# A change to a kernel

A Trainium2 kernel in raw Bass. Each change is traced through the code before it is run; then its result is given, and at the end why.

## The inputs

From the reference program:

~~~python
D_MODEL = 1024
BATCH = 1
SEQ = 1024
DEPTH = 2
DEC_BATCH = 1
DEC_SEQ = 64
PAST_LEN = 256
CHUNK = 64
Q_BLOCK = 128
N_EVEN = (DEPTH + 1) // 2
N_ODD = DEPTH // 2
HEAD_DIM = 64
H_A = 4
DK_A = HEAD_DIM
DV_A = 2 * HEAD_DIM
H_B = 8
DK_B = HEAD_DIM
H_C = D_MODEL // HEAD_DIM
C_PAST_CHUNKS = 8
C_BAND_PAST = C_PAST_CHUNKS * CHUNK
REL_CLIP = 256
D_FF = 4 * D_MODEL
NORM_EPS = 1e-6
A_QK = H_A * 2 * DK_A
A_V = H_A * DV_A
B_QK = H_B * DK_B
D_IN_EVEN = 2 * A_QK + A_V + 3 * B_QK + H_B
D_MIX = A_V + B_QK
NEG_INF = -1e30
kernel_name = 'hybrid_streaming_encoder_step'
_drawn_inputs = setup_inputs
def setup_inputs(seed: int = 0) -> dict:
    key = jax.random.key(seed)
    ks = jax.random.split(key, 32)
    def nrm(k, shape, scale=1.0):
        return scale * jax.random.normal(k, shape, jnp.float32)
    w_c = min(C_BAND_PAST, PAST_LEN)
    return {
        'x_prompt': nrm(ks[0], (BATCH, SEQ, D_MODEL)),
        'x_sample': nrm(ks[1], (DEC_BATCH, DEC_SEQ, D_MODEL)),
        'cache_a_k': nrm(ks[2], (N_EVEN, DEC_BATCH, PAST_LEN, H_A, 2 * DK_A)),
        'cache_a_v': nrm(ks[3], (N_EVEN, DEC_BATCH, PAST_LEN, H_A, DV_A)),
        'cache_b_k': nrm(ks[4], (N_EVEN, DEC_BATCH, PAST_LEN, H_B, DK_B)),
        'cache_b_v': nrm(ks[5], (N_EVEN, DEC_BATCH, PAST_LEN, H_B, DK_B)),
        'cache_b_logf': jax.nn.log_sigmoid(2.0 + nrm(ks[6], (N_EVEN, DEC_BATCH, PAST_LEN, H_B), 0.5)),
        'cache_c_k': nrm(ks[7], (N_ODD, DEC_BATCH, w_c, H_C, HEAD_DIM)),
        'cache_c_v': nrm(ks[8], (N_ODD, DEC_BATCH, w_c, H_C, HEAD_DIM)),
        'w_in_even': nrm(ks[9], (N_EVEN, D_MODEL, D_IN_EVEN), D_MODEL ** -0.5),
        'b_forget': 2.0 + nrm(ks[10], (N_EVEN, H_B), 0.1),
        'lam_q1': nrm(ks[11], (N_EVEN, DK_A), 0.1),
        'lam_k1': nrm(ks[12], (N_EVEN, DK_A), 0.1),
        'lam_q2': nrm(ks[13], (N_EVEN, DK_A), 0.1),
        'lam_k2': nrm(ks[14], (N_EVEN, DK_A), 0.1),
        'subln_g': 1.0 + nrm(ks[15], (N_EVEN, DV_A), 0.05),
        'w_out_even': nrm(ks[16], (N_EVEN, D_MIX, D_MODEL), D_MIX ** -0.5),
        'w_in_odd': nrm(ks[17], (N_ODD, D_MODEL, 3 * D_MODEL), D_MODEL ** -0.5),
        'rel_bias': nrm(ks[18], (N_ODD, H_C, 2 * REL_CLIP + 1), 0.5),
        'w_out_odd': nrm(ks[19], (N_ODD, D_MODEL, D_MODEL), D_MODEL ** -0.5),
        'g_pre_mix': 1.0 + nrm(ks[20], (DEPTH, D_MODEL), 0.05),
        'g_post_mix': 1.0 + nrm(ks[21], (DEPTH, D_MODEL), 0.05),
        'g_pre_ffn': 1.0 + nrm(ks[22], (DEPTH, D_MODEL), 0.05),
        'g_post_ffn': 1.0 + nrm(ks[23], (DEPTH, D_MODEL), 0.05),
        'w_ffn_up': nrm(ks[24], (DEPTH, D_MODEL, D_FF), D_MODEL ** -0.5),
        'w_ffn_down': nrm(ks[25], (DEPTH, D_FF, D_MODEL), D_FF ** -0.5),
    }
def setup_inputs(seed=0):
    import zlib
    import numpy as np
    out = dict(_drawn_inputs(seed))
    spreads = {}
    factors = {}
    for name, (base, spread) in spreads.items():
        noise = np.random.default_rng([zlib.crc32(name.encode()), seed]).standard_normal(out[name].shape)
        drawn = base * np.exp(spread * noise) if base else spread * noise
        out[name] = __import__('jax').numpy.asarray(drawn.astype(out[name].dtype))
    for name, factor in factors.items():
        out[name] = (out[name] * factor).astype(out[name].dtype)
    return out
~~~

## The kernel

This version passes the check below. Parts that the changes do not touch are left out, as marked.

~~~python
import concourse.bass as bass
from concourse import mybir
from contextlib import ExitStack, contextmanager
P = 128
D_MODEL, D_FF = 1024, 4096
KT_D = D_MODEL // P
N_PROMPT, N_SAMPLE, N_CACHE = 1024, 64, 256
TOK = N_PROMPT + N_SAMPLE
CHUNKS = [(0, 384), (384, 384), (768, 320)]
GROUPS = 8
FF_GROUPS = 8
KCOLS = N_PROMPT + N_CACHE + N_SAMPLE
QCOLS = TOK + 64
C_BAND = 640
SAMPLE = 8
ORDER = [7, 6, 5, 4, 3, 2, 1, SAMPLE, 0]
S_AT = [24, 18, 12, 8, 4, 0, 0, 0, 0]
NEG = -1e30
EPS = 1e-6
# ... lines 20 to 30 left out
    first = SAMPLE if b == SAMPLE else k0 // P
# ... lines 32 to 34 left out
        self.what, self.block, self.m, self.tiles, self.engine = what, block, m, tiles, engine
# ... lines 36 to 58 left out
        u.bank = n % 2
        u.prev = flat[n - 2] if n >= 2 else None
    return slots, flat, count
USES = {k: bank_uses(k) for k in "ABC"}
class Section:
    def __init__(self, kind, layer, reps, per, units=0, att="", g0=0, proj=False, f=0, last=False, nxt=0):
        self.kind, self.layer, self.reps, self.per = kind, layer, reps, per
        self.units = units
        self.att, self.g0, self.proj = att, g0, proj
        self.f, self.last, self.nxt = f, last, nxt
        self.base, self.unit, self.loaded = {}, 0, 0
    def at(self, i, name, k=0):
        v = self.base.get(name, 0) + k
        return v if self.reps == 1 else i * self.per.get(name, 0) + v
# ... lines 73 to 76 left out
STAGE = [0, 1, 2, 0]
def stage_loads(units):
    return {f"ld{s}": 16 * sum(STAGE[u] == s for u in units) for s in range(3)}
def add(*counts):
# ... lines 81 to 86 left out
def make_sections():
# ... lines 88 to 102 left out
    for layer in (0, 1):
# ... lines 104 to 113 left out
        for f, reps in ((0, 1), (1, FF_GROUPS - 2), (FF_GROUPS - 1, 1)):
            last = f == FF_GROUPS - 1
# ... lines 116 to 118 left out
    base, unit, loaded = add(dict(whi=4, wlo=4), quad, {name: 1 for name in FROM_ONE}), 0, 4
    for s in out:
# ... lines 121 to 123 left out
        base = add(base, {name: v * s.reps for name, v in s.per.items()})
# ... lines 125 to 127 left out
def section(kind, layer, last=False):
    return next(s for s in SECTIONS if s.kind == kind and s.layer == layer and (not last or s.last))
NORMS = {0: dict(pre=("pre_mix", 0)), 1: dict(post=("post_mix", 0), pre=("pre_ffn", 0)),
         2: dict(post=("post_ffn", 0), pre=("pre_mix", 1)), 3: dict(post=("post_mix", 1), pre=("pre_ffn", 1)),
         4: dict(post=("post_ffn", 1))}
JOBS = [(n, c, part) for n in range(5) for c in range(3) for part in ("post", "pre") if part in NORMS[n]]
GAINS = [(which, layer) for which in ("pre_mix", "post_mix", "pre_ffn", "post_ffn") for layer in (0, 1)]
# ... lines 135 to 142 stand in the diff
LAST_TICK = 4 * 2 + 6
# ... lines 144 to 149 stand in the diff
    f32, f32r, bf16 = mybir.dt.float32, mybir.dt.float32r, mybir.dt.bfloat16
    ALU, ACT, AX = mybir.AluOpType, mybir.ActivationFunctionType, mybir.AxisListType
    ctx = ExitStack()
    with ctx:
        spot = [-(-nc.sbuf_base // 32) * 32]
        def place(name, offset, shape, dt=f32, size=4):
            for n in shape[1:]:
                size *= n
            assert offset + size <= nc.sbuf_usable_end, (name, offset, size)
            return nc.alloc_sbuf_tensor_at(name, shape, dt, offset=offset), offset + -(-size // 32) * 32
        def own(name, shape, dt=f32, size=4):
            t, spot[0] = place(name, spot[0], shape, dt, size)
            return t
        XH, XL = own("XH", [P, 8 * TOK], f32r), own("XL", [P, 8 * TOK], f32r)
# ... lines 164 to 166 left out
        ident, ones = own("ident", [P, P]), own("ones", [P, P])
        identb, trib = own("identb", [P, P], bf16, 2), own("trib", [P, P], bf16, 2)
        G = own("G", [P, 8 * KT_D])
        subg, bF, nlam = own("subg", [P, 1]), own("bF", [8, 1]), own("nlam", [P, 1])
        halfpow = own("halfpow", [P, 3])
        ST, RS = own("ST", [P, 3]), own("RS", [P, 3])
# ... lines 173 to 175 left out
        r, xb = spot[0], 8 * TOK * 4
        XRES, _ = place("XRES", r, [P, 8 * TOK])
        U, _ = place("U", r, [P, 8 * TOK], f32r)
        ACC, z = place("ACC", r + xb, [P, 8 * TOK])
        QT, z1 = place("QT", z, [P, TOK])
        KT, z1 = place("KT", z1, [P, KCOLS])
# ... lines 182 to 190 stand in the diff
        Kh, a = place("Kh", a, [P, KCOLS], f32r)
        Kl, a = place("Kl", a, [P, KCOLS], f32r)
        V, a = place("V", a, [P, 11, P])
        BIAS, a = place("BIAS", a, [P, 2, KCOLS])
        f0 = a
        PR, a = place("PR", a, [P, 2, 2, N_PROMPT])
        PT, a = place("PT", a, [P, 2, 8, P])
        OT, a = place("OT", a, [P, TOK])
        ON, a = place("ON", a, [P, P])
        assert a <= z
        ZF, f1 = place("ZF", f0, [8, KCOLS])
        FA, f1 = place("FA", f1, [8, KCOLS])
        LF, f1 = place("LF", f1, [8, KCOLS])
        NC, f1 = place("NC", f1, [8, KCOLS])
        ZZ, f1 = place("ZZ", f1, [8, KCOLS])
# ... lines 206 to 210 left out
        x_scr = [nc.dram_tensor(f"x_scr{n}", (P, 8 * TOK), f32).ap() for n in range(3)]
        o_scr = nc.dram_tensor("o_scr", (GROUPS, P, TOK), f32).ap()
# ... lines 213 to 215 left out
        ps = ctx.enter_context(nc.psum_tensor("ps", [P, 8, 512], f32))
        def semaphore(name):
            return ctx.enter_context(nc.semaphore("s_" + name))
        names = ("D evA evD "
# ... lines 220 to 223 left out
                 "ms rs on2 "
                 "ost os0 os1 ohi olo "
                 "uhi um uu").split()
# ... lines 227 to 233 stand in the diff
            if not isinstance(value, int) or value > 0:
                eng.wait_ge(sem[name], value)
        @contextmanager
# ... lines 237 to 242 left out
        def ct(buf, c, k, n=1):
            o, w = CHUNKS[c]
            return buf[:, 8 * o + k * w:8 * o + (k + n) * w]
        def gain(which, k):
            j = KT_D * GAINS.index(which) + k
            return G[:, j:j + 1]
# ... lines 249 to 255 left out
        def transposed(use, bank):
            rows = [P if use.what == "V" and t != SAMPLE + 2 else N_SAMPLE if use.what == "V" else t[1] for t in use.tiles]
            first = use.tiles[0] if use.what == "V" else use.tiles[0][0] // P
            buf = V[:, :, :] if use.what == "V" else PT[:, use.m, :, :]
            full = sum(n == P for n in rows)
            out = []
            if full:
                out.append((buf[:, first:first + full, :].rearrange("p t q -> p (t q)"), bank[:, 0:full * P]))
            if full < len(rows):
                last = use.tiles[-1] if use.what == "V" else first + full
                out.append((buf[0:N_SAMPLE, last, :], bank[0:N_SAMPLE, full * P:(full + 1) * P]))
            return out
        @block.sync
        def _(sp):
            def load_unit(sec, i, k, u, prev):
                n = sec.pick(i, sec.loaded + k, sec.per["wlo"])
                wait(sp, "wlo", sec.pick(i, sec.loaded + k - prev + 1, sec.per["wlo"]))
                sp.dma_start(WS[STAGE[u]][:, :], w_in[n, :, :]).then_inc(sem[f"ld{STAGE[u]}"], 16)
# ... lines 274 to 284 stand in the diff
            sp.wait_ge(sem["rel"], 3)
            sp.dma_start(rel_t.ap(), RB1[:, :]).then_inc(sem["rels"], 16)
            sp.wait_ge(sem["rels"], 16)
            sp.dma_start(toep_scr, bass.AP(rel_t, P - 1, [[768, 16], [-1, P], [1, C_BAND]])).then_inc(sem["toep"], 16)
            for sec in SECTIONS:
                if sec.kind == "T0":
                    wait(sp, "uu", sec.at(None, "uu"))
# ... lines 292 to 363 left out
        def _(pool):
            def lo_unit(sec, i, k, u):
                pool.wait_ge(sem["whi"], sec.pick(i, sec.loaded + k + 1, sec.per["wlo"]))
                pool.tensor_tensor(WL[u][:, :], WS[STAGE[u]][:, :], WH[u][:, :].bitcast(f32), ALU.subtract)\
                    .then_inc(sem["wlo"], 1)
            def norm(n, c, what):
                o, w = CHUNKS[c]
                cols = slice(8 * o, 8 * (o + w))
                if what == "post_load" and n in (2, 4):
                    pool.wait_ge(sem["D"], section("FF", n // 2 - 1, True).at(None, "D", 12 + 8 * (c + 1)))
                    pool.wait_ge(sem[f"xst{c}"], 16 * (n - 1))
                    pool.dma_start(ct(XRES, c, 0, 8), x_scr[n - 2][:, cols]).then_inc(sem[f"xl{c}"], 16)
                elif what in ("post_pow", "pre_pow"):
                    j = JOBS.index((n, c, what[:-4]))
                    pool.wait_ge(sem["st"], j + 1)
                    full = w // P
                    ins = pool.tensor_tensor(RS[:, 0:full], ST[:, 0:full], halfpow[:, 0:full], ALU.pow)
                    if w % P:
                        h = w % P
                        ins = pool.tensor_tensor(RS[0:h, full:full + 1], ST[0:h, full:full + 1], halfpow[0:h, 0:1], ALU.pow)
                    ins.then_inc(sem["pw"], 1)
                elif what == "post_x":
                    j = nth_of(n, c, "post")
                    pool.wait_ge(sem["xs"], j + 1)
                    pool.wait_ge(sem[f"xl{c}"], 16 * (n + 1))
                    pool.tensor_tensor(ct(XRES, c, 5, 3), ct(XRES, c, 5, 3), ct(ACC, c, 5, 3), ALU.add).then_inc(sem["xuP"], 1)
                    pool.wait_ge(sem["xuP"], j + 1)
                    pool.wait_ge(sem["xuD"], j + 1)
                    dst = y_out if n == 4 else x_scr[n - 1]
                    pool.dma_start(dst[:, cols], ct(XRES, c, 0, 8)).then_inc(sem[f"xst{c}"], 16)
                elif what == "pre_lo":
                    j = nth_of(n, c, "pre")
                    pool.wait_ge(sem["hh"], j + 1)
                    pool.tensor_tensor(ct(XL, c, 4, 4), ct(ACC, c, 4, 4), ct(XH, c, 4, 4).bitcast(f32), ALU.subtract)\
                        .then_inc(sem["hlP"], 1)
                    if n in (1, 3):
                        pool.wait_ge(sem["hlP"], j + 1)
                        pool.wait_ge(sem["hlD"], j + 1)
                        pool.memset(ct(ACC, c, 0, 8), 0.0).then_inc(sem["az"], 1)
# ... lines 403 to 421 stand in the diff
                        if s >= 6:
                            lo_unit(sec, None, s - 6, s - 6)
                        if sec.layer == 1:
                            norm_at(2, NORM_ON + s)
                elif sec.kind == "ATT":
                    if sec.g0 % GROUPS == 0:
                        norms_over(pool, sec)
                        pool.memset(Qh[:, TOK:QCOLS].bitcast(f32), 0.0).then_inc(sem["pad"], 1)
                        pool.memset(Ql[:, TOK:QCOLS].bitcast(f32), 0.0).then_inc(sem["pad"], 1)
                    with runs(pool, sec) as i:
# ... lines 432 to 443 left out
                        if not sec.proj:
                            lo_unit(sec, i, 0, 3)
                            for o in range(8):
                                pool.wait_ge(sem["ohi"], sec.at(i, "ohi", o + 1))
                                src = (QT, VT)[o % 2] if o < 7 else OT
                                for c, (t0, w) in enumerate(CHUNKS):
                                    ins = pool.tensor_tensor(ct(XL, c, o), src[:, t0:t0 + w], ct(XH, c, o).bitcast(f32), ALU.subtract)
                                ins.then_inc(sem["olo"], 1)
                elif sec.kind == "OUT":
                    n = 1 + 2 * sec.layer
                    pool.wait_ge(sem["D"], sec.at(None, "D", 1))
                    for c, (t0, w) in enumerate(CHUNKS):
                        if n == 3:
                            pool.wait_ge(sem[f"xst{c}"], 32)
# ... lines 458 to 463 stand in the diff
                else:
                    with runs(pool, sec) as i:
                        for t in range(12):
                            if t >= 8:
                                lo_unit(sec, i, t - 8, t - 8)
# ... lines 469 to 474 stand in the diff
                                norm_at(2 + 2 * sec.layer, t - 3)
                    if sec.last and sec.layer == 1:
                        for tick in range(NORM_ON, LAST_TICK + 1):
                            norm_at(4, tick)
        @block.scalar
        def _(act):
            def hi_unit(sec, i, k, u, uses, release):
                st = STAGE[u]
                act.wait_ge(sem[f"ld{st}"], sec.at(i, f"ld{st}", 16 * uses))
                wait(act, "D", release)
# ... lines 485 to 513 stand in the diff
                if u == 0:
                    act.activation(QT[:, t0:t0 + w], bank[:, 0:w], ACT.Copy, scale=0.125).then_inc(sem["evA"], 1)
                elif u == 1 and c < 2:
                    act.copy(KT[:, t0:t0 + w], bank[:, 0:w]).then_inc(sem["evA"], 1)
                elif u == 1:
                    act.copy(KT[:, t0:N_PROMPT], bank[:, 0:N_PROMPT - t0])
                    act.copy(KT[:, N_PROMPT + N_CACHE:], bank[:, N_PROMPT - t0:w]).then_inc(sem["evA"], 1)
                else:
                    act.copy(VT[:, t0:t0 + w], bank[:, 0:w]).then_inc(sem["evA"], 1)
            first = Section("START", 0, 1, {})
            act.nop().then_inc(sem["xA"], 1)
            for u in range(3):
# ... lines 526 to 534 stand in the diff
            act.copy(RB1[:, 0:383], RB0[:, 512:513].to_broadcast([16, 383])).then_inc(sem["rel"], 1)
            act.wait_ge(sem["const"], 96)
            act.wait_ge(sem["rels"], 16)
            for sec in SECTIONS:
                if sec.kind == "T0":
# ... lines 540 to 545 stand in the diff
                            norm_at(2, NORM_ON + s)
                    if sec.layer == 0:
                        for c, (t0, w) in enumerate(CHUNKS):
                            act.wait_ge(sem["D"], 10 + c)
                            act.activation(ZF[:, t0:t0 + w], ps[0:8, (9 + c) % 2, 0:w], ACT.Identity, bias=bF[:, 0:1])\
                                .then_inc(sem["evA"], 1)
# ... lines 552 to 554 left out
                        act.activation(FA[:, 0:TOK], FA[:, 0:TOK], ACT.Exp, scale=-1.0).then_inc(sem["fexp"], 1)
                        act.wait_ge(sem["fexp"], 1)
                        act.activation(FA[:, 0:TOK], FA[:, 0:TOK], ACT.Ln, bias=1.0).then_inc(sem["flog"], 1)
                elif sec.kind == "ATT":
# ... lines 559 to 562 left out
                    with runs(act, sec) as i:
                        def empty(use):
# ... lines 565 to 574 left out
                            for dst, src in transposed(use, bank):
                                ins = act.copy(dst, src)
# ... lines 577 to 594 left out
                        def output_hi(o):
# ... lines 596 to 600 left out
                            src = (QT, VT)[o % 2] if o < 7 else OT
                            for c, (t0, w) in enumerate(CHUNKS):
                                ins = act.copy(ct(XH, c, o), src[:, t0:t0 + w])
                            ins.then_inc(sem["ohi"], 1)
                        wait(act, "S", sec.at(i, "S"))
                        act.wait_ge(sem["evA"], sec.at(i, "evA"))
# ... lines 607 to 611 left out
                        for s in range(11):
# ... lines 613 to 629 left out
                            if sec.proj and s < 9:
                                empty_dense(s)
                                if s >= 6:
                                    hi_unit(sec, i, s - 6, s - 6, 1, sec.at(i, "D", s + 1))
                            if not sec.proj and 1 <= s < 8:
                                output_hi(s - 1)
                        if not sec.proj:
                            output_hi(7)
                elif sec.kind == "OUT":
                    for t in range(24):
                        q, c, u = t // 12, t % 12 // 4, t % 4
# ... lines 641 to 646 stand in the diff
                        norm_at(1 + 2 * sec.layer, t - 15)
                else:
                    with runs(act, sec) as i:
                        for t in range(12):
                            c, u = t // 4, t % 4
                            w = CHUNKS[c][1]
# ... lines 653 to 655 left out
                            act.activation(TU[:, t % 2, 0:w], ps[:, t % 6, 0:w], ACT.Relu).then_inc(sem["evA"], 1)
                            act.wait_ge(sem["evA"], sec.at(i, "evA", t + 1))
                            if sec.f == 0:
                                act.wait_ge(sem[f"xst{c}"], 16 * (1 + 2 * sec.layer))
                            act.activation(ct(U, c, u), TU[:, t % 2, 0:w], ACT.Square).then_inc(sem["uhi"], 1)
                            if c == 2:
                                hi_unit(sec, i, u, u, 2 if u == 3 else 1, sec.at(i, "D", t + 1))
# ... lines 663 to 669 stand in the diff
                            if sec.last:
                                norm_at(2 + 2 * sec.layer, t - 3)
                    if sec.last and sec.layer == 1:
                        for tick in range(NORM_ON, LAST_TICK + 1):
                            norm_at(4, tick)
        @block.vector
        def _(dve):
            def norm(n, c, what):
                part, step = what.split("_")
                w = CHUNKS[c][1]
# ... lines 680 to 698 stand in the diff
                    for q in range(full + (h > 0)):
                        v = P if q < full else h
                        ins = dve.tensor_scalar(DG[0:v, q * P:q * P + v], ident[0:v, 0:v], RS[0:v, q:q + 1], None, ALU.mult)
                    ins.then_inc(sem["dg"], 1)
                elif step in ("x", "h"):
                    src = ACC if step == "x" else XRES
                    dve.wait_ge(sem["rb"], j + 1)
                    if step == "h" and n:
                        dve.wait_ge(sem["xuP"], nth_of(n, c, "post") + 1)
# ... lines 708 to 714 stand in the diff
                        ins.then_inc(sem["xs"], 1)
                        dve.wait_ge(sem["xs"], nth_of(n, c, "post") + 1)
                        dve.wait_ge(sem[f"xl{c}"], 16 * (n + 1))
                        dve.tensor_tensor(ct(XRES, c, 0, 5), ct(XRES, c, 0, 5), ct(ACC, c, 0, 5), ALU.add).then_inc(sem["xuD"], 1)
                elif step == "lo":
                    dve.wait_ge(sem["hh"], nth_of(n, c, "pre") + 1)
                    dve.tensor_tensor(ct(XL, c, 0, 4), ct(ACC, c, 0, 4), ct(XH, c, 0, 4).bitcast(f32), ALU.subtract)\
                        .then_inc(sem["hlD"], 1)
            def norm_at(n, tick):
                for c, what in norm_pieces("dve", n, tick):
                    norm(n, c, what)
            for name in ("ttr", "xD"):
# ... lines 727 to 735 stand in the diff
                    for k in range(2):
                        dve.tensor_tensor_reduce(out=LQ[:, 2 * k, :], in0=LQ[:, 2 * k, :], in1=LQ[:, 2 * k + 1, :],
                                                 scale=1.0, scalar=0.0, op0=ALU.mult, op1=ALU.add,
                                                 accum_out=LP[:, k:k + 1]).then_inc(sem["lamdot"], 1)
                    dve.wait_ge(sem["evA"], 12)
                    dve.scalar_tensor_tensor(out=FA[:, 0:TOK], in0=ZF[:, 0:TOK], scalar=-1.0, in1=ZF[:, 0:TOK],
                                             op0=ALU.mult, op1=ALU.max).then_inc(sem["fabs"], 1)
# ... lines 743 to 746 left out
                    dve.tensor_scalar(nlam[:, :], nlam[:, :], -LAM_INIT, None, ALU.add).then_inc(sem["lam"], 1)
                    dve.wait_ge(sem["flog"], 1)
                    for t0, t1, to in ((0, N_PROMPT, 0), (N_PROMPT, TOK, N_PROMPT + N_CACHE)):
# ... lines 750 to 759 left out
                elif sec.kind == "ATT":
# ... lines 761 to 765 left out
                    with runs(dve, sec) as i:
# ... lines 767 to 769 left out
                            dve.wait_ge(sem["S"], sec.at(i, "S", 2 * s + m + 1))
# ... lines 771 to 777 left out
                        def set_free(s):
                            if s < 2:
                                wait(dve, "xpe", sec.at(i, "xpe"))
                            else:
                                last = [use for use in USES[kind][1] if use.what == "T" and use.block == ORDER[s - 2]][-1]
                                dve.wait_ge(sem["xpe"], sec.at(i, "xpe", last.n + 1))
                        def empty(use, s):
                            dve.wait_ge(sem["xpe"], sec.at(i, "xpe", use.n + 1))
                            bank = ps[:, 6 + use.bank, :]
                            if use.what != "PV":
                                for dst, src in transposed(use, bank):
                                    ins = dve.tensor_copy(dst, src)
                                ins.then_inc(sem["xD"], 1)
# ... lines 791 to 793 left out
                            if kind != "A":
                                dve.tensor_scalar(ON[:, 0:64], bank[:, 0:64], RI[:, q:q + 1], None, ALU.mult)
                                dve.tensor_scalar(ON[:, 64:P], bank[:, 64:P], RI[:, q + 1:q + 2], None, ALU.mult).then_inc(sem["xD"], 1)
# ... lines 797 to 803 stand in the diff
                            dve.wait_ge(sem["ex"], sec.at(i, "ex", 2 * s + 2))
                            dve.reciprocal(RI[:, q:q + 2], L[:, q:q + 2]).then_inc(sem["ri"], 1)
                            if kind == "A":
                                dve.wait_ge(sem["ri"], sec.at(i, "ri", s + 1))
                                dve.scalar_tensor_tensor(out=CS[:, s % 2:s % 2 + 1], in0=L[:, q:q + 1], scalar=RI[:, q + 1:q + 2],
                                                         in1=nlam[:, 0:1], op0=ALU.mult, op1=ALU.mult).then_inc(sem["cs"], 1)
                                dve.wait_ge(sem["cs"], sec.at(i, "cs", s + 1))
                                dve.scalar_tensor_tensor(out=PR[:, s % 2, 0, 0:n], in0=PR[:, s % 2, 1, 0:n], scalar=CS[:, s % 2:s % 2 + 1],
                                                         in1=PR[:, s % 2, 0, 0:n], op0=ALU.mult, op1=ALU.add).then_inc(sem["comb"], 1)
                        def normed(k):
                            dve.wait_ge(sem["rs"], sec.at(i, "rs", k + 1))
                            dve.tensor_scalar(ON[:, :], ON[:, :], RSO[:, k % 2:k % 2 + 1], None, ALU.mult).then_inc(sem["on2"], 1)
                        dve.wait_ge(sem["qkhi"], sec.at(i, "qkhi", 1))
                        dve.tensor_tensor(Ql[:, 0:TOK], QT[:, :], Qh[:, 0:TOK].bitcast(f32), ALU.subtract).then_inc(sem["qklo"], 1)
# ... lines 818 to 820 left out
                        if kind == "C":
                            for m in range(2):
                                dve.memset(BIAS[0:64, m, C_BAND - 64:C_BAND], NEG)
                                ins = dve.memset(BIAS[64:P, m, 0:64], NEG)
# ... lines 825 to 850 left out
                elif sec.kind == "FF":
                    with runs(dve, sec) as i:
# ... lines 853 to 855 left out
                            dve.wait_ge(sem["evA"], sec.at(i, "evA", t + 1))
# ... lines 857 to 863 left out
                        for t in range(12):
                            c, u = t // 4, t % 4
                            w = CHUNKS[c][1]
                            for v in (2 * t, 2 * t + 1):
                                dve.wait_ge(sem["D"], sec.at(i, "D", 12 + v + 1))
                                if sec.f == 0:
                                    dve.wait_ge(sem["az"], 3 * sec.layer + c + 1)
                                else:
                                    dve.wait_ge(sem["evD"], sec.at(i, "evD", v + 1 - 24))
                                acc = ct(ACC, c, 2 * u + v % 2)
                                dve.tensor_tensor(acc, ps[:, v % 6, 0:w], acc, ALU.add).then_inc(sem["evD"], 1)
                            if sec.last:
                                norm_at(2 + 2 * sec.layer, t - 3)
                    if sec.last and sec.layer == 1:
                        for tick in range(NORM_ON, LAST_TICK + 1):
                            norm_at(4, tick)
        @block.tensor
        def _(pe):
            def norm(n, c, what):
# ... lines 883 to 902 stand in the diff
                    norm(n, c, what)
            def product(bank, w, c, slot, k, m, src, tiles, lo):
                t, p = m // 3, m % 3
                wt = (WH, WH, WL)[p][slot][:, (k + t) * P:(k + t + 1) * P]
                xt = ct((src, lo[0], src)[p], c, t + (0, lo[1], 0)[p])
                return pe.matmul(bank[:, 0:w], wt, xt, start=m == 0, stop=m == 3 * tiles - 1, skip_group_check=False)
            def step(bank, c, slot):
                for m in range(N_MM):
                    ins = product(bank, CHUNKS[c][1], c, slot, 0, m, XH, KT_D, (XL, 0))
                ins.then_inc(sem["D"], 1)
            def weights(sec, i, u):
                per = {"ATT": 3, "FF": 8}.get(sec.kind, 0)
                pe.wait_ge(sem["wlo"], sec.pick(i, sec.unit + u + 1, per))
            def h_ready(n, c):
                pe.wait_ge(sem["hlD"], nth_of(n, c, "pre") + 1)
                pe.wait_ge(sem["hlP"], nth_of(n, c, "pre") + 1)
# ... lines 919 to 927 stand in the diff
                        c, u = (s // 3, s % 3) if s < 9 else (s - 9, 3)
                        if s >= 2:
                            pe.wait_ge(sem["evA"], sec.at(None, "evA", s - 1))
                        else:
                            wait(pe, "evD", sec.at(None, "evD", s - 5))
                        if c == 0:
                            weights(sec, None, u)
                        if u == 0:
                            h_ready(2 * sec.layer, c)
# ... lines 937 to 942 stand in the diff
                        pe.wait_ge(sem["pad"], 2 * (sec.layer + 1))
                        pe.wait_ge(sem["hs"], nth_of(2 * sec.layer, 2, "pre") + 1)
                    with runs(pe, sec) as i:
                        def scores(s, m):
                            q0, k0, n, _ = block_of(kind, ORDER[s])
                            wait(pe, "ttr", sec.at(i, "ttr", 2 * (s - 1) + m + 1 if s else 0))
# ... lines 949 to 951 left out
                            for b, o in enumerate(range(0, n, 512)):
                                w = min(512, n - o)
                                out = ps[:, 2 + 2 * m + b, :]
# ... lines 955 to 960 left out
                                ins = pe.matmul(out[:, 0:w], Ql[rows, q], Kh[rows, k], start=False, stop=True)
                            ins.then_inc(sem["S"], 1)
                        def use_bank(use, s):
# ... lines 964 to 970 left out
                            if use.what == "V":
                                pe.wait_ge(sem["evA"], sec.at(i, "evA"))
                                for k, t in enumerate(use.tiles):
                                    t0, v = (t * P, P) if t < 8 else (N_PROMPT, N_SAMPLE)
                                    ins = pe.transpose(bank[0:v, k * P:(k + 1) * P], VT[:, t0:t0 + v], ident[:, :])
                            elif use.what == "T":
                                k, st = s - 1, (s - 1) % 2
# ... lines 978 to 981 left out
                                for n, (o, v, _) in enumerate(use.tiles):
                                    ins = pe.transpose(bank[0:v, n * P:(n + 1) * P], PR[:, st, use.m, o:o + v], ident[:, :])
                            elif use.what == "OT":
# ... lines 985 to 990 left out
                                ins = pe.transpose(bank[:, 0:P], ON[:, :], ident[:, :])
                            else:
# ... lines 993 to 998 left out
                                for m in range(1 if kind == "A" else 2):
                                    f = slice(0, P) if kind == "A" else slice(64 * m, 64 * m + 64)
                                    for n, (o, v, t) in enumerate(use.tiles):
                                        ins = pe.matmul(bank[:, f], PT[0:v, m, o // P, :], V[0:v, t, f],
                                                        start=n == 0, stop=n == len(use.tiles) - 1)
                            ins.then_inc(sem["xpe"], 1)
                        for s in range(11):
                            uses = USES[kind][0][s]
                            last = 23 if s and S_AT[min(s, 8)] < 12 else 10
# ... lines 1008 to 1013 left out
                                    pe.wait_ge(sem["evA"], sec.at(i, "evA"))
                                elif s >= 2:
                                    pe.wait_ge(sem["evA"], sec.at(i, "evA", s - 1))
                                if c == 0:
                                    weights(sec, i, u)
                            for m in range(N_MM + 1):
# ... lines 1020 to 1025 left out
                                if s < 9 and sec.proj and m < N_MM:
                                    ins = product(ps[:, s % 2, :], CHUNKS[c][1], c, u, 0, m, XH, KT_D, (XL, 0))
# ... lines 1028 to 1030 left out
                    pe.wait_ge(sem["evA"], sec.at(None, "evA"))
# ... lines 1032 to 1036 left out
                            pe.wait_ge(sem["evA"], sec.at(None, "evA", t - 5))
# ... lines 1038 to 1046 left out
                                pe.wait_ge(sem["evA"], sec.at(i, "evA", t - 5))
                            else:
                                pe.wait_ge(sem["evD"], sec.at(i, "evD", t - 5))
# ... lines 1050 to 1064 left out
                                    pe.wait_ge(sem["evA"], sec.at(i, "evA", 7 + v))
                                else:
                                    pe.wait_ge(sem["evD"], sec.at(i, "evD", v - 5))
# ... lines 1068 to 1121 left out
        bf_in=a["b_forget"][0].reshape(8, 1), lam_in=np.concatenate([a[n] for n in ("lam_q1", "lam_k1", "lam_q2", "lam_k2")]),
        kcache=kcache, vcache=vcache, logf_cache=a["cache_b_logf"][0, 0].T, alibi=alibi, rel_bias=a["rel_bias"][0],
        ident_in=np.eye(P, dtype=np.float32), identb_in=np.eye(P).astype(ml_dtypes.bfloat16), tri_in=causal)
# ... lines 1125 to 1150 left out
~~~

## The check

Each version is built for the chip and then run in the instruction-level simulator with its race detector on. The run must end, and the outputs must be finite and agree with the reference within bounds. A version can fail by a data race, a semaphore race, a deadlock, NaN or inf, wrong values, a read of memory that it has not written, or a refusal by the build. The simulator fills memory that was never written with NaN and refuses most reads of bytes that still belong to an earlier tile. The race detector takes semaphore waits and drains, with what follows from them, as order. Queue order serves between TensorE's matmuls and transposes, except in the row-tile case below; on another engine it does not order a compute instruction's write after an earlier compute instruction's read, whatever the distance. It also counts as data races, when nothing orders them, two engines on one PSUM bank and 32-partition quadrant, reads included; two matmuls from different row tiles of one tiling mode into one bank and quadrant; and two Pool instructions in which different Q7 cores both read or both write the same 16 partitions, the cores being counted from each operand's start partition. A wait on an engine's compute instruction covers its earlier compute instructions. Most reads of SBUF or PSUM bytes last written under another tensor's name are refused, padding included.

## Change 1, to the kernel above

~~~diff
--- before.py
+++ after.py
@@ -135,8 +135,8 @@
 def nth_of(n, c, part):
     return [j for j in JOBS if j[2] == part].index((n, c, part))
 PLAN = {
-    "act": [(0, "post_sq"), (3, "pre_sq"), (6, "pre_hi")],
-    "dve": [(0, "post_red"), (1, "post_diag"), (2, "post_x"), (3, "pre_red"), (4, "pre_diag"), (5, "pre_h"), (6, "pre_lo")],
+    "act": [(2, "pre_sq"), (5, "pre_hi")],
+    "dve": [(1, "post_diag"), (2, "post_x"), (3, "pre_red"), (4, "pre_diag"), (5, "pre_h"), (6, "pre_lo")],
     "pe": [(1, "post_stat"), (2, "post_bc"), (4, "pre_stat"), (5, "pre_bc")],
     "pool": [(0, "post_load"), (1, "post_pow"), (2, "post_x"), (4, "pre_pow"), (6, "pre_lo")],
 }
@@ -144,6 +144,11 @@
 def norm_pieces(engine, n, tick):
     return [(c, what) for c in range(3) for at, what in PLAN[engine]
             if 4 * c + at == tick and what.split("_")[0] in NORMS[n]]
+SQUARES = 3 * KT_D
+def square_of(n, t):
+    if n % 2:
+        return t % 12 // 4, t % 4 == 0 and t < 12
+    return t // KT_D, t % KT_D == 0
 NORM_ON = 9
 def build_program(nc, x_in, w_in, gains_in, subg_in, bf_in, lam_in, kcache, vcache, logf_cache, alibi, rel_bias,
                   ident_in, identb_in, tri_in, y_out, k_out, v_out, logf_out, vband_out):
@@ -182,9 +187,9 @@
         VT, z1 = place("VT", z1, [P, TOK])
         TU, z2 = place("TU", z, [P, 2, 384])
         TS, _ = place("TS", z2, [P, 2, 384])
-        SQ, z1 = place("SQ", z1, [P, 4 * 384])
-        PSa, z1 = place("PSa", z1, [P, 384])
-        PSb, z1 = place("PSb", z1, [P, 384])
+        SQ, z1 = place("SQ", z1, [P, 2, 384])
+        PSO, z1 = place("PSO", z1, [P, TOK])
+        PSX, z1 = place("PSX", z1, [P, 384])
         DG, z1 = place("DG", z1, [P, 384])
         Qh, a = place("Qh", r, [P, QCOLS], f32r)
         Ql, a = place("Ql", a, [P, QCOLS], f32r)
@@ -227,7 +232,7 @@
         sem = {n: semaphore(n) for n in names}
         sem.update({n: semaphore(n) for n in (
             "xl0 xl1 xl2 xst0 xst1 xst2 "
-            "sq red ps sta st pw dg rb xs xuD xuP hs hh hlD hlP az").split()})
+            "sqo sum sqx ps sta st pw dg rb xs xuD xuP hs hh hlD hlP az").split()})
         sem.update({n: semaphore(n) for n in "const pad ones fabs fexp flog fl flogf fscan fst lamdot lamexp lam rbias rel rels toep vb".split()})
         block = ctx.enter_context(nc.Block())
         def wait(eng, name, value):
@@ -274,11 +279,11 @@
             def load_quad(sec, i, k, units=4):
                 for u in range(units):
                     load_unit(sec, i, k + u, u, (1, 4, 4, 3)[u])
+            for dst, src in ((ident, ident_in), (identb, identb_in), (trib, tri_in), (G, gains_in), (subg, subg_in), (bF, bf_in)):
+                sp.dma_start(dst[:, :], src).then_inc(sem["const"], 16)
             for u in range(3):
                 sp.dma_start(WS[u][:, :], w_in[u, :, :]).then_inc(sem[f"ld{u}"], 16)
             sp.dma_start(RB0[:, :], rel_bias).then_inc(sem["rbias"], 16)
-            for dst, src in ((ident, ident_in), (identb, identb_in), (trib, tri_in), (G, gains_in), (subg, subg_in), (bF, bf_in)):
-                sp.dma_start(dst[:, :], src).then_inc(sem["const"], 16)
             sp.wait_ge(sem["wlo"], 1)
             sp.dma_start(WS[0][:, :], w_in[3, :, :]).then_inc(sem["ld0"], 16)
             sp.dma_start(vband_out, vcache[8:16, :, :, :]).then_inc(sem["vb"], 16)
@@ -403,19 +408,28 @@
             def norm_at(n, tick):
                 for c, what in norm_pieces("pool", n, tick):
                     norm(n, c, what)
+            def sum_square(n, t):
+                c, first = square_of(n, t)
+                o, w = CHUNKS[c]
+                pool.wait_ge(sem["sqo"], SQUARES * (n - 1) + t + 1)
+                if first:
+                    pool.tensor_copy(PSO[:, o:o + w], SQ[:, t % 2, 0:w]).then_inc(sem["sum"], 1)
+                else:
+                    pool.wait_ge(sem["sum"], SQUARES * (n - 1) + t)
+                    pool.tensor_tensor(PSO[:, o:o + w], PSO[:, o:o + w], SQ[:, t % 2, 0:w], ALU.add).then_inc(sem["sum"], 1)
             first = Section("START", 0, 1, dict(wlo=4))
             for c, (o, w) in enumerate(CHUNKS):
                 pool.dma_start(ct(XRES, c, 0, 8), x_in[:, 8 * o:8 * (o + w)]).then_inc(sem[f"xl{c}"], 16)
             pool.memset(ones[:, :], 1.0).then_inc(sem["ones"], 1)
             pool.memset(halfpow[:, :], -0.5).then_inc(sem["ones"], 1)
             pool.wait_ge(sem["ones"], 2)
-            lo_unit(first, None, 0, 0)
+            for u in range(3):
+                lo_unit(first, None, u, u)
             for c in range(3):
                 norm(0, c, "pre_pow")
                 norm(0, c, "pre_lo")
-                if c == 0:
-                    for u in (1, 2, 3):
-                        lo_unit(first, None, u, u)
+                if c == 1:
+                    lo_unit(first, None, 3, 3)
             for sec in SECTIONS:
                 if sec.kind == "T0":
                     for s in range(9):
@@ -458,6 +472,7 @@
                         src = x_in if n == 1 else x_scr[1]
                         pool.dma_start(ct(XRES, c, 0, 8), src[:, 8 * t0:8 * (t0 + w)]).then_inc(sem[f"xl{c}"], 16)
                     for t in range(24):
+                        sum_square(n, t)
                         if t % 12 >= 8:
                             lo_unit(sec, None, 4 * (t // 12) + t % 4, t % 4)
                         norm_at(n, t - 15)
@@ -469,6 +484,9 @@
                             if sec.f == 0:
                                 norm_at(1 + 2 * sec.layer, NORM_ON + t)
                         for t in range(12):
+                            if sec.last:
+                                sum_square(2 + 2 * sec.layer, 2 * t)
+                                sum_square(2 + 2 * sec.layer, 2 * t + 1)
                             if t >= 8 and t - 8 < sec.nxt:
                                 lo_unit(sec, i, 4 + t - 8, t - 8)
                             if sec.last:
@@ -485,29 +503,22 @@
                 act.copy(WH[u][:, :], WS[st][:, :]).then_inc(sem["whi"], 1)
             def norm(n, c, what):
                 w = CHUNKS[c][1]
-                if what in ("post_sq", "pre_sq"):
-                    part = what[:-3]
-                    j = JOBS.index((n, c, part))
-                    if part == "pre":
-                        if n == 0:
-                            act.wait_ge(sem[f"xl{c}"], 16)
-                        else:
-                            act.wait_ge(sem["xuD"], nth_of(n, c, "post") + 1)
-                            act.wait_ge(sem["xuP"], nth_of(n, c, "post") + 1)
-                    elif n in (1, 3):
-                        act.wait_ge(sem["evA"], section("OUT", n // 2).at(None, "evA", 12 + 4 * (c + 1)))
+                if what == "pre_sq":
+                    if n == 0:
+                        act.wait_ge(sem[f"xl{c}"], 16)
                     else:
-                        act.wait_ge(sem["evD"], section("FF", n // 2 - 1, True).at(None, "evD", 8 * (c + 1)))
-                    for h in range(2):
-                        wait(act, "red", 2 * j + h)
-                        act.activation(SQ[:, 0:4 * w], ct(ACC if part == "post" else XRES, c, 4 * h, 4), ACT.Square)\
-                            .then_inc(sem["sq"], 1)
+                        act.wait_ge(sem["xuD"], nth_of(n, c, "post") + 1)
+                        act.wait_ge(sem["xuP"], nth_of(n, c, "post") + 1)
+                    act.activation(ct(ACC, c, 0, 8), ct(XRES, c, 0, 8), ACT.Square).then_inc(sem["sqx"], 1)
                 elif what == "pre_hi":
                     act.wait_ge(sem["hs"], nth_of(n, c, "pre") + 1)
                     act.copy(ct(XH, c, 0, 8), ct(ACC, c, 0, 8)).then_inc(sem["hh"], 1)
             def norm_at(n, tick):
                 for c, what in norm_pieces("act", n, tick):
                     norm(n, c, what)
+            def square(n, t, src):
+                wait(act, "sum", SQUARES * (n - 1) + t - 1)
+                return act.activation(SQ[:, t % 2, 0:CHUNKS[square_of(n, t)[0]][1]], src, ACT.Square)
             def empty_qkv(s, bank):
                 c, u = s // 3, s % 3
                 t0, w = CHUNKS[c]
@@ -526,9 +537,8 @@
                 hi_unit(first, None, u, u, 1, 0)
             for c in range(3):
                 norm(0, c, "pre_sq")
-                norm(0, c, "pre_hi")
-                if c == 0:
-                    hi_unit(first, None, 3, 3, 2, 0)
+            norm(0, 0, "pre_hi")
+            hi_unit(first, None, 3, 3, 2, 0)
             act.wait_ge(sem["rbias"], 16)
             act.copy(RB1[:, 383:767], RB0[:, 129:513][:, ::-1]).then_inc(sem["rel"], 1)
             act.copy(RB1[:, 767:768], RB0[:, 128:129]).then_inc(sem["rel"], 1)
@@ -540,6 +550,8 @@
                     for s in range(9):
                         act.wait_ge(sem["D"], sec.at(None, "D", s + 1))
                         empty_qkv(s, ps[:, s % 2, :])
+                        if sec.layer == 0 and s in (0, 2):
+                            norm(0, 1 + s // 2, "pre_hi")
                         if s >= 6:
                             hi_unit(sec, None, s - 6, s - 6, 1, sec.at(None, "D", s + 1))
                         if sec.layer == 1:
@@ -641,6 +653,7 @@
                         w = CHUNKS[c][1]
                         act.wait_ge(sem["D"], sec.at(None, "D", t + 1))
                         act.copy(ct(ACC, c, 4 * q + u), ps[:, t % 6, 0:w]).then_inc(sem["evA"], 1)
+                        square(1 + 2 * sec.layer, t, ps[:, t % 6, 0:w]).then_inc(sem["sqo"], 1)
                         if c == 2:
                             uses = (2 if STAGE[u] == 0 else 1) * q + (2 if u == 3 else 1)
                             hi_unit(sec, None, 4 * q + u, u, uses, sec.at(None, "D", t + 1))
@@ -663,7 +676,10 @@
                             if sec.f == 0:
                                 norm_at(1 + 2 * sec.layer, NORM_ON + t)
                         for t in range(12):
-                            u = t % 4
+                            c, u = t // 4, t % 4
+                            for v in (2 * t, 2 * t + 1) if sec.last else ():
+                                act.wait_ge(sem["evD"], sec.at(i, "evD", v + 1))
+                                square(2 + 2 * sec.layer, v, ct(ACC, c, v % 8)).then_inc(sem["sqo"], 1)
                             if t >= 8 and u < sec.nxt:
                                 uses = {0: 3, 3: 4}.get(u, 2)
                                 hi_unit(sec, i, 4 + u, u, uses, sec.at(i, "D", 12 + 2 * (t + 1)))
@@ -680,19 +696,16 @@
                 j = JOBS.index((n, c, "pre" if step == "lo" else part))
                 if step == "red":
                     wait(dve, "sta", j)
-                    for h, buf in enumerate((PSa, PSb)):
-                        dve.wait_ge(sem["sq"], 2 * j + h + 1)
-                        dve.tensor_reduce(buf[:, 0:w], SQ[:, 0:4 * w].rearrange("p (k w) -> p w k", k=4), AX.X, ALU.add)\
-                            .then_inc(sem["red"], 1)
-                    dve.wait_ge(sem["red"], 2 * j + 2)
-                    dve.tensor_tensor(PSa[:, 0:w], PSa[:, 0:w], PSb[:, 0:w], ALU.add).then_inc(sem["ps"], 1)
+                    dve.wait_ge(sem["sqx"], nth_of(n, c, "pre") + 1)
+                    dve.tensor_reduce(PSX[:, 0:w], ct(ACC, c, 0, 8).rearrange("p (k w) -> p w k", k=8), AX.X, ALU.add)\
+                        .then_inc(sem["ps"], 1)
                 elif step == "diag":
                     full, h = w // P, w % P
                     dve.wait_ge(sem["sta"], j + 1)
                     wait(dve, "pw", j)
-                    ins = dve.tensor_scalar(ST[:, 0:full], ps[:, 6, 0:full], 1.0 / D_MODEL, EPS, ALU.mult, ALU.add)
+                    ins = dve.tensor_scalar(ST[:, 0:full], ps[:, 6 + j % 2, 0:full], 1.0 / D_MODEL, EPS, ALU.mult, ALU.add)
                     if h:
-                        ins = dve.tensor_scalar(ST[0:h, full:full + 1], ps[0:h, 6, full:full + 1], 1.0 / D_MODEL, EPS, ALU.mult, ALU.add)
+                        ins = dve.tensor_scalar(ST[0:h, full:full + 1], ps[0:h, 6 + j % 2, full:full + 1], 1.0 / D_MODEL, EPS, ALU.mult, ALU.add)
                     ins.then_inc(sem["st"], 1)
                     dve.wait_ge(sem["pw"], j + 1)
                     wait(dve, "rb", j)
@@ -708,7 +721,7 @@
                         dve.wait_ge(sem["xuD"], nth_of(n, c, "post") + 1)
                     for k in range(KT_D):
                         ins = dve.scalar_tensor_tensor(out=ct(ACC, c, k), in0=ct(src, c, k), scalar=gain(NORMS[n][part], k),
-                                                       in1=ps[:, 7, 0:w], op0=ALU.mult, op1=ALU.mult)
+                                                       in1=ps[:, 6 + j % 2, 0:w], op0=ALU.mult, op1=ALU.mult)
                     if step == "h":
                         ins.then_inc(sem["hs"], 1)
                     else:
@@ -727,9 +740,9 @@
                 dve.nop().then_inc(sem[name], 1)
             dve.wait_ge(sem["const"], 96)
             dve.tensor_scalar(subg[:, :], subg[:, :], 1.0 - LAM_INIT, None, ALU.mult).then_inc(sem["lam"], 1)
-            for c in range(3):
-                for what in ("pre_red", "pre_diag", "pre_h", "pre_lo"):
-                    norm(0, c, what)
+            for c, what in ((0, "red"), (1, "red"), (0, "diag"), (0, "h"), (2, "red"), (0, "lo"),
+                            (1, "diag"), (1, "h"), (1, "lo"), (2, "diag"), (2, "h"), (2, "lo")):
+                norm(0, c, "pre_" + what)
             for sec in SECTIONS:
                 if sec.kind == "T0" and sec.layer == 0:
                     dve.wait_ge(sem["fl"], 80)
@@ -797,7 +810,7 @@
                                 return
                             dve.tensor_scalar(ON[:, :], bank[:, 0:P], RI[:, q:q + 1], None, ALU.mult).then_inc(sem["xD"], 1)
                             dve.wait_ge(sem["xD"], sec.at(i, "xD", use.nth))
-                            dve.tensor_tensor_reduce(out=SQ[:, 0:P], in0=ON[:, :], in1=ON[:, :], scale=1.0 / P, scalar=EPS,
+                            dve.tensor_tensor_reduce(out=SQ[:, 0, 0:P], in0=ON[:, :], in1=ON[:, :], scale=1.0 / P, scalar=EPS,
                                                      op0=ALU.mult, op1=ALU.add, accum_out=MS[:, k % 2:k % 2 + 1]).then_inc(sem["ms"], 1)
                         def sums(s):
                             q, n = 2 * (s % 2), block_of(kind, ORDER[s])[2]
@@ -883,20 +896,24 @@
                 part, step = what.split("_")
                 w, j = CHUNKS[c][1], JOBS.index((n, c, part))
                 if step == "stat":
-                    pe.wait_ge(sem["ps"], j + 1)
-                    wait(pe, "st", j)
+                    if part == "post":
+                        src = PSO[:, CHUNKS[c][0]:CHUNKS[c][0] + w]
+                        pe.wait_ge(sem["sum"], SQUARES * (n - 1) + (12 + 4 * (c + 1) if n % 2 else 8 * (c + 1)))
+                    else:
+                        src = PSX[:, 0:w]
+                        pe.wait_ge(sem["ps"], nth_of(n, c, "pre") + 1)
+                    if j >= 2:
+                        pn, pc, pp = JOBS[j - 2]
+                        pe.wait_ge(sem["xs" if pp == "post" else "hs"], nth_of(pn, pc, pp) + 1)
                     for q in range(-(-w // P)):
                         v = min(P, w - q * P)
-                        ins = pe.matmul(ps[0:v, 6, q:q + 1], PSa[:, q * P:q * P + v], ones[:, 0:1], start=True, stop=True)
+                        ins = pe.matmul(ps[0:v, 6 + j % 2, q:q + 1], src[:, q * P:q * P + v], ones[:, 0:1], start=True, stop=True)
                     ins.then_inc(sem["sta"], 1)
                 else:
                     pe.wait_ge(sem["dg"], j + 1)
-                    if j:
-                        pn, pc, pp = JOBS[j - 1]
-                        pe.wait_ge(sem["xs" if pp == "post" else "hs"], nth_of(pn, pc, pp) + 1)
                     for q in range(-(-w // P)):
                         v = min(P, w - q * P)
-                        ins = pe.matmul(ps[:, 7, q * P:q * P + v], ones[0:v, :], DG[0:v, q * P:q * P + v], start=True, stop=True)
+                        ins = pe.matmul(ps[:, 6 + j % 2, q * P:q * P + v], ones[0:v, :], DG[0:v, q * P:q * P + v], start=True, stop=True)
                     ins.then_inc(sem["rb"], 1)
             def norm_at(n, tick):
                 for c, what in norm_pieces("pe", n, tick):
@@ -919,9 +936,9 @@
             for name in ("S", "xpe"):
                 pe.nop().then_inc(sem[name], 1)
             pe.wait_ge(sem["ones"], 2)
-            for c in range(3):
-                norm(0, c, "pre_stat")
-                norm(0, c, "pre_bc")
+            norm(0, 0, "pre_stat")
+            norm(0, 0, "pre_bc")
+            norm(0, 1, "pre_stat")
             for sec in SECTIONS:
                 if sec.kind == "T0":
                     for s in range(3 * sec.units):
@@ -937,6 +954,8 @@
                         step(ps[:, s % 2, :], c, u)
                         if sec.layer == 1:
                             norm_at(2, NORM_ON + s)
+                        elif s < 3:
+                            norm(0, *((1, "pre_bc"), (2, "pre_stat"), (2, "pre_bc"))[s])
                 elif sec.kind == "ATT":
                     kind = sec.att
                     if sec.g0 % GROUPS == 0:
~~~

### Trace

1. Hunks in order.
- PLAN: ACT drops `post_sq`, with `pre_sq` at 2 and `pre_hi` at 5. DVE drops `post_red`.
- New `SQUARES = 24` and `square_of`.
- SBUF: SQ becomes [P,2,384]; PSa/PSb become PSO [P,TOK] and PSX [P,384].
- Semaphores: `sq red` become `sqo sum sqx`.
- SP: the const DMAs are issued first.
- Pool: new `sum_square` in OUT and the last FF; start order of `lo_unit` changes.
- ACT: `pre_sq` writes ACC; new `square` reads PSUM in OUT and ACC in the last FF; `pre_hi` of chunks 1 and 2 moves into T0.
- DVE: one reduce from ACC to PSX; banks `6 + j % 2`; new start order; SQ index in ATT.
- PE: stat and bc use bank `6 + j % 2`; chunks 1 and 2 of norm 0 move into T0.

2. Space. Old SQ+PSa+PSb+DG was 6144+1536+1536+1536 = 10752 bytes. The new set is 3072+4352+1536+1536 = 10496. It is smaller, and `square` uses at most 384 of 384 columns. Closed.

3. Start order: can it deadlock? ACT runs sq0, sq1, sq2, then hi0, which waits `hs` 1. DVE runs red0, then red1 (`sta` 1), then diag0, h0, then red2 (`sta` 2). PE runs stat0, bc0, stat1, where stat1 needs `ps` 2, given by red1. In T0, step s=0 needs `wlo` 1 and `hlD`/`hlP` 1; lo0 needs `hh` 1. PE then does bc1 (`dg` 2: DVE diag1 needs `pw` 2 from Pool, which is past its lo0). ACT after D 1 does hi1 with `hs` 2, after bc1. After s=1 comes stat2 (`ps` 3, `hs` 1), after s=2 bc2. bc2 needs `pw` 3: Pool is there after lo1 (`hh` 2) and `lo_unit(3)`, whose `whi` 4 ACT gives before T0. s=3 needs `hlP` 2 and s=6 needs `hlP` 3, both reachable. No cycle. Constants: DVE still waits `const` 96 before its first use of ident and G.

4. ACC as scratch for squares. For n>0, `pre_sq` waits `xuD` and `xuP`, so both readers of ACC in post_x are finished. red waits `sqx`. h rewrites ACC after `rb`, which follows `ps`, the stat and `dg`, so the reduce has finished reading. PSX reuse: red waits `sta` ≥ j, which covers the previous pre stat. Closed.

5. stat j writes bank 6+j%2 after `xs` or `hs` of job j-2, the last DVE reader of that bank among the norm jobs. Job j-1 sits in the other bank. In ATT, PE waits for the last `hs` of norm 0 or 2 (`nth_of(2 * sec.layer, 2, "pre") + 1`), so both banks are released. Closed.

6. Tick order with the new PLAN. ACT: 2 sq0, 5 hi0, 6 sq1, 9 hi1, 10 sq2, 13 hi2. DVE post_x0 is at tick 2 and red0 at 3; h0 at 5 gives `hs` for hi0 at 5; lo0 at 6. PE at 5 does pre_bc0, then post_stat1, while DVE does h0, then diag1. The orders match.

7. Counts of `sqo` and `sum`. Odd n: chunk c gets t = 4c..4c+3 and 12+4c..15+4c. PE waits 12+4(c+1), the last one. Even n: chunk c gets v = 8c..8c+7, and the wait is 8(c+1). `ct(ACC, c, v % 8)` equals DVE's `2 * u + v % 2`. SQ reuse: square t waits `sum` ≥ 24(n-1)+t-1, so entry t-2 in the same half has been read. Pool waits on `sum` between its own PSO updates. `first` overwrites PSO from the previous norm, whose stats PE issued before the matmuls that lead to this `sqo`. Closed.

8. The new PSUM read in OUT. ACT now has:
`act.copy(ct(ACC, c, 4 * q + u), ps[:, t % 6, 0:w]).then_inc(sem["evA"], 1)`
`square(1 + 2 * sec.layer, t, ps[:, t % 6, 0:w]).then_inc(sem["sqo"], 1)`
The bank is released by `evA` on the copy, and the square reads the same bank afterwards. What does PE wait for before reusing that bank? The printed line is `pe.wait_ge(sem["evA"], sec.at(None, "evA", t - 5))`, unchanged.
- t=6 (bank 0): waits evA base+1, reached by copy 0. Square 0 reads bank 0 after copy 0 in ACT's queue and increments only `sqo`. To cover it PE would need base+2 (copy 1), or `sqo`.
- t=11 (bank 5): waits base+6, copy 5. Square 5 is not covered.

9. Could another wait cover square 0? A wait on an engine's compute instruction covers its earlier compute instructions, so any PE wait reached through ACT's copy 1 or later would do.
- Weights: the units of q=0 were converted before OUT. OUT's own `hi_unit` calls run at ACT t=8..11 and t=20..23 (c=2) and feed PE only from t=12. They cover squares up to 8 at t=12 and up to 11 at t=15, so banks reused at t=12..17 are safe. They do nothing for t=6..11.
- Norm pieces: PE's run with tick t-15, so a `sum` wait (post_stat, tick 1) appears only at t=16.
- Pool's `sum` and `sqo` chain reaches PE in that stat, and before it through `wlo`, from t=12, or through PE's `evA` waits, which cover only squares older than the one that read the bank.
- Lines 1032 to 1036 and 1038 to 1046 are left out apart from the printed wait. The diff adds nothing to PE's OUT loop, and `sqo` and `sum` are new names, so no unseen line there waits on them.

10. Consequence for t=6..11: PE writes columns `0:w` of bank t%6 with `start=True` on its first matmul, and ACT reads the same bank on all 128 partitions. Nothing orders the write after that read. The Trainium skill's PSUM page says two engines on one bank and quadrant at once collide, and that the bank must be guarded by semaphore. In time, six steps of matmuls probably separate them, but the check takes waits, not distance, as order.

11. The last FF's squares read ACC after `evD` v+1. DVE's next write to that chunk is post_x, which follows `rb` of a stat that waited on `sum`, so this one is ordered. ATT's write to `SQ[:, 0, 0:P]` comes after norm 2's sums through stat and `sta`, and OUT's squares follow ATT through D. Both close.

12. Weighing: start order, ACC scratch, counts, banks 6 and 7 and SQ reuse all close. The read in step 8 stays open, first met in layer 0's OUT at t=6, and is missing on every schedule because it is a missing wait. No deadlock or never-written read was found ahead of it. The forecast is a data race between ACT's square reading PSUM bank 0 and PE's sixth-later matmul group writing it.

Verdict before the run: it fails with a data race (chance of passing: 6 in 100).

### Result

The version failed with a data race.

~~~text
PsumBankConflict: PSUM bank conflict (core 0): PE WRITE(ps) and the earlier Activation READ(ps) both use PSUM bank 0, partitions 0-31, and nothing orders them: the earlier instruction is Activation instruction #502 and engine PE is only synchronized with Activation instructions through #501.
Prior Instruction I-2375 : ACT Activation out=[dt.float32@SQ_89_set:[[768, 128], [1, 384]]] in=[dt.float32@ps_set:[[4096, 128], [1, 384]], 0, 1, 0] func=ActivationFunctionType.Square  update:S[s_sqo]++1
Current Instruction I-9361 :  PE Matmult wait:S[s_evA]>=76 out=[dt.float32@ps_set:[[4096, 128], [1, 384]]] in=[dt.float32r@XH_49_set+3072:[[8704, 128], [1, 384]], dt.float32r@WH2_53_set:[[1024, 128], [1, 128]]] start_tensor_calc=True stop_tensor_calc=False tile_size=(128, 128) tile_position=(0, 0) 
~~~

## Trying a fix

Step 8 found this: PE's matmul waits `s_evA` >= 76, ACT's copy 0 in layer 0's OUT, while Activation #502, the `Square` of bank 0, follows the covered #501. Reading the square from ACC leaves each bank's last read under `evA` and keeps `sqo` behind the copy.

~~~diff
--- before.py
+++ after.py
@@ -654,5 +654,6 @@
                         act.wait_ge(sem["D"], sec.at(None, "D", t + 1))
                         act.copy(ct(ACC, c, 4 * q + u), ps[:, t % 6, 0:w]).then_inc(sem["evA"], 1)
-                        square(1 + 2 * sec.layer, t, ps[:, t % 6, 0:w]).then_inc(sem["sqo"], 1)
+                        act.wait_ge(sem["evA"], sec.at(None, "evA", t + 1))
+                        square(1 + 2 * sec.layer, t, ct(ACC, c, 4 * q + u)).then_inc(sem["sqo"], 1)
                         if c == 2:
                             uses = (2 if STAGE[u] == 0 else 1) * q + (2 if u == 3 else 1)
~~~

The copy becomes the only ACT read of the bank, and PE's existing wait covers it. The wait for `t + 1` counts exactly that copy, so the square reads finished fp32 data and no cycle arises. DVE rewrites ACC only after `rb`, which follows `sum` and `sqo`. No space or semaphore total changes. The remaining risk is a second fault in the new norm order or banks 6 and 7 that the first one hid, perhaps in left-out lines. Chance of passing: 84 in 100.

The patched version passed the check.

The run confirms that with the square reading ACC, PE's unchanged `evA` wait suffices; the patched version was not run on a chip. The patch cures the fault. It gives up the direct square from PSUM, and ACT now waits for each copy before squaring it. A PE wait that counts `sqo` before bank reuse could also mend it, but its place lies partly among left-out lines. The earlier doubts were not tested alone.

## Why change 1 failed

Two engines may not be on one PSUM bank and quadrant at the same time; the Trainium skill's PSUM page gives that rule. Before the change the copy was the last read of each OUT bank, since `post_sq` squared ACC, so `evA` released it rightly. By that page a real overlap raises `PSUM_COLLISION` and can corrupt the read. A chip is harmed when ACT lags enough for the two to meet, or for the write to come before the read; how often was not measured.

The trace in hindsight. Steps 8 and 10 decided it, and the message confirms them for t=6. Step 9 ruled out other cover; its PE side, the `weights` and norm calls in OUT, rests on left-out lines. Races at t=7..11 were not run separately.

Three details are wrong, and none touches the verdict. Step 1 says that PE's chunks 1 and 2 of norm 0 move into T0, but `norm(0, 1, "pre_stat")` stays before it, as step 3 has it. Step 10 counts six steps of matmuls between the read and the write, but only the five steps t=1..5 lie between D of step 0 and the write at t=6. Step 11 puts ATT's write to `SQ[:, 0, 0:P]` after norm 2's sums, but the printed branch returns before that write when `kind != "A"`. Kind A belongs to layer 0, as the even-layer inputs suggest although `make_sections` is mostly left out, so the write comes before norm 1's first square, and only the order through D matters there.

The patched version keeps the start order, the `6 + j % 2` banks, the ACC scratch and the PSO sums and passes, which settles the doubts of steps 3 to 7 and 11 for the simulator only.

To carry over. When a change adds another read of a PSUM bank, check that the next writer is ordered after every read of it: the increment that it waits on must sit on the last read or on a later compute instruction or explicit drain of that engine, or another wait must cover that read.
